# A change to a kernel

A Trainium2 kernel in Tile. Each change is traced through the code before it is run; then its result is given, and at the end why.

## The inputs

From the reference program:

~~~python
D_MODEL = 1024
BATCH = 1
SEQ = 512
DEPTH = 1
POOL_WIDTH = D_MODEL // 2
POOL_WINDOWS = (2, 4, 8, 16)
N_POOL_GROUPS = len(POOL_WINDOWS)
POOL_GROUP = POOL_WIDTH // N_POOL_GROUPS
N_HEADS = 8
HEAD_DIM = 64
ATTN_WIDTH = N_HEADS * HEAD_DIM
MOBA_BLOCK = 256
MOBA_TOPK = 3
Q_CHUNK = 32
D_FF = 4 * D_MODEL
N_BRANCHES = 2
IN_WIDTH = POOL_WIDTH + 3 * ATTN_WIDTH + N_BRANCHES * D_MODEL
EPS = 1e-6
NEG = -1e30
DEPTH_2 = 2
N_MIXERS = 2
N_DIFF_LAYERS = (DEPTH_2 + 1) // 2
N_SWA_LAYERS = DEPTH_2 // 2
DIFF_HEADS = 8
DIFF_HEAD_DIM = D_MODEL // DIFF_HEADS // 2
DIFF_Q_BLOCK = 128
SWA_Q_HEADS = 16
SWA_KV_HEADS = 4
SWA_GROUP = SWA_Q_HEADS // SWA_KV_HEADS
SWA_HEAD_DIM = D_MODEL // SWA_Q_HEADS
WINDOW = 128
SWA_BLOCK = WINDOW
ROPE_DIM = 64
ROPE_THETA = 10000.0
D_FF_2 = 2816
CONV_WIDTH = 3
PLE_DIM = 256
_drawn_inputs = setup_inputs
def setup_inputs(seed=0):
    out = dict(first_inputs(seed))
    for name, value in second_inputs(seed + 1).items():
        if name != "x":
            out[name + "_2"] = value
    return out
def setup_inputs(seed=0):
    import zlib
    import numpy as np
    out = dict(_drawn_inputs(seed))
    spreads = {}
    factors = {'norm_mix_pre': 3.202,
     'b_gate': 25.634,
     'pool_scale': 11.615,
     'norm_mix_post': 11.205,
     'norm_mlp_pre': 17.527,
     'norm_mlp_post': 13.638,
     'ple_norm_2': 52.101,
     'diff_lambda_2': 5.525,
     'diff_subln_2': 9.155,
     'swa_sinks_2': 29.904,
     'ffn_conv_b_2': 14.106,
     'attn_norm_2': 2.691,
     'ffn_norm_2': 5.331}
    for name, (base, spread) in spreads.items():
        noise = np.random.default_rng([zlib.crc32(name.encode()), seed]).standard_normal(out[name].shape)
        drawn = base * np.exp(spread * noise) if base else spread * noise
        out[name] = __import__('jax').numpy.asarray(drawn.astype(out[name].dtype))
    for name, factor in factors.items():
        out[name] = (out[name] * factor).astype(out[name].dtype)
    return out
~~~

## The kernel

This version passes the check below. Parts that the changes do not touch are left out, as marked.

~~~python
import numpy as np
from contextlib import ExitStack
import concourse.bass as bass
import concourse.tile as tile
from concourse import mybir
F32 = mybir.dt.float32
F32R = mybir.dt.float32r
I32 = mybir.dt.int32
AF = mybir.ActivationFunctionType
OP = mybir.AluOpType
AX = mybir.AxisListType
PSUM = bass.MemoryType.PSUM
S = 512
D = 1024
KT = D // 128
NT = S // 128
# ... lines 17 to 26 left out
class Net:
    def __init__(self, tc, a, out, ctx, stop=None):
        self.tc, self.nc, self.a, self.out, self.ctx, self.stop = tc, tc.nc, a, out, ctx, stop
        pool = lambda *p, **k: ctx.enter_context(tc.tile_pool(*p, **k))
        self.const = pool(name="const", bufs=1)
        self.wp = pool(name="wp", bufs=3)
        self.up = pool(name="up", bufs=1)
        self.hp = pool(name="hp", bufs=1)
        self.ps = pool(name="ps", bufs=1, space=PSUM)
# ... lines 36 to 38 left out
        self.marks = set()
        self.consts()
    def mm_ps(self, shape=(128, S)):
        banks = (("mm", 2), ("sc", 2), ("mm", 2), ("sc", 2), ("pv", 1))[:self.wide]
        self.bank = (self.bank + 1) % len(banks)
        tag, bufs = banks[self.bank]
        return self.ps.tile(list(shape), F32, name=tag, tag=tag, bufs=bufs)
    def sc_ps(self, shape=(128, S)):
        return self.ps.tile(list(shape), F32, name="sc", tag="sc", bufs=2)
    def pv_ps(self, shape=(128, S)):
        return self.ps.tile(list(shape), F32, name="pv", tag="pv", bufs=1)
    def st_ps(self, shape=(128, S)):
        return self.ps.tile(list(shape), F32, name="st", tag="st", bufs=1)
    def tr_ps(self, shape=(128, S)):
        return self.ps.tile(list(shape), F32, name="tr", tag="tr", bufs=2)
# ... lines 54 to 63 left out
        hi = self.wp.tile(shape, F32R, name="whi", tag="whi", bufs=4)
# ... lines 65 to 72 left out
    def stage(self, w, k0, kt, c0, nc_):
        st = self.wp.tile([128, kt, nc_], F32, name="wst", tag="wst", bufs=2)
        self.nc.sync.dma_start(st, w[k0 * 128:(k0 + kt) * 128, c0:c0 + nc_].rearrange("(k p) n -> p k n", p=128))
# ... lines 76 to 79 left out
        nc.tensor.matmul(ps, ah, bh, start=first, stop=False)
        nc.tensor.matmul(ps, ah, bl, start=False, stop=False)
        nc.tensor.matmul(ps, al, bh, start=False, stop=last)
    def tiles(self, w, k0, kt, cols):
        for i in range(0, len(cols), 2):
            pair = cols[i:i + 2]
            if len(pair) == 2 and pair[1] != pair[0] + 128:
                st = self.wp.tile([128, kt, 256], F32, name="wst", tag="wst", bufs=2)
# ... lines 88 to 90 left out
            else:
                st = self.stage(w, k0, kt, pair[0], 128 * len(pair))
            for j in range(len(pair)):
                yield self.w_split(st[:, :, j * 128:(j + 1) * 128], [128, kt, 128])
    def linear_steps(self, w, x, cols, evac, k0=0, group=1, order=None, ready=None):
# ... lines 96 to 100 left out
        while n < len(cols):
# ... lines 102 to 105 left out
            for i, k in enumerate(order):
                if ready and n == 0:
                    yield ready(k)
                for j in range(m):
                    wh, wl = ahead[j]
                    self.mm3(ps[j], (wh[:, k, :], wl[:, k, :]), x[k], i == 0, i == kt - 1)
                    yield 648.0
            ahead = ahead[m:]
            for j in range(m):
                evac(n + j, ps[j])
            n += m
# ... lines 117 to 124 stand in the diff
                if state["held"] not in self.marks:
                    return None
                state["held"] = None
            while True:
                try:
                    r = next(lin)
                except StopIteration:
                    state["end"] = True
                    return None
                if isinstance(r, float):
                    return r
                if r not in self.marks:
                    state["held"] = r
                    return None
        def run(until):
            nonlocal l
            while l < until:
                r = advance()
                if r is None:
# ... lines 144 to 160 stand in the diff
        nc, a, const = self.nc, self.a, self.const
        self.ident = const.tile([128, 128], F32, name="ident")
        ji = const.tile([128, 128], F32, name="ji")
        nc.gpsimd.iota(ji, pattern=[[1, 128]], base=0, channel_multiplier=-1,
                       allow_small_or_imprecise_dtypes=True)
        nc.vector.tensor_scalar(self.ident, ji, 0.0, None, op0=OP.is_equal)
        self.rows = const.tile([128, 128], F32, name="rows")
        nc.gpsimd.memset(self.rows, 0.0)
        self.cols = const.tile([128, 128], F32, name="cols")
# ... lines 170 to 178 left out
        self.ones = const.tile([128, 2], F32, name="ones")
        nc.vector.memset(self.ones[:, 0:1], 1.0 / D)
        nc.vector.memset(self.ones[:, 1:2], 1.0 / 128)
    def load_cols(self, names):
# ... lines 183 to 187 left out
            n0, n1 = min(n0, n), max(n1, n + src.shape[0])
        ps = self.tr_ps((128, 128))
        nc.tensor.transpose(ps, self.rows, self.ident)
        nc.vector.tensor_copy(self.cols[:, n0:n1], ps[:, n0:n1])
    def c(self, name, i):
        j = self.col[name][0] + i
# ... lines 194 to 202 stand in the diff
            inv = rt.tile([128, 2], F32, name="inv")
            nc.scalar.dma_start(inv, a["rope_const"])
            ang = rt.tile([128, S], F32, name="ang")
            nc.vector.tensor_copy(ang, pos)
            nc.vector.tensor_scalar(ang, ang, inv[:, 0:1], None, op0=OP.mult)
            self.cos = self.dr.tile([128, S], F32, name="cos")
            self.sin = self.dr.tile([128, S], F32, name="sin")
            magic = 1.5 * 2.0 ** 23
            c1 = 6.28125
            c2 = 2 * np.pi - 6.28125
            kk = rt.tile([128, S], F32, name="kk")
            for dst, shift, add in ((self.sin, 0.0, 0.0), (self.cos, 0.25, np.pi / 2)):
                nc.vector.tensor_scalar(kk, ang, 1.0 / (2 * np.pi), shift, op0=OP.mult, op1=OP.add)
                nc.vector.tensor_scalar(kk, kk, magic, None, op0=OP.add)
                nc.vector.tensor_scalar(kk, kk, -magic, None, op0=OP.add)
                r = rt.tile([128, S], F32, name="red", tag="red")
                nc.vector.scalar_tensor_tensor(r, kk, -c1, ang, op0=OP.mult, op1=OP.add)
                nc.vector.scalar_tensor_tensor(r, kk, -c2, r, op0=OP.mult, op1=OP.add)
                nc.vector.tensor_scalar(r, r, float(add), float(np.float32(3.1415925)), op0=OP.add, op1=OP.min)
                nc.vector.tensor_scalar(r, r, float(np.float32(-3.1415925)), None, op0=OP.max)
                nc.scalar.activation(r, r, AF.Sin, scale=inv[:, 1:2] if dst is self.sin else 1.0)
                nc.scalar.dma_start(dst, r)
    def rsqrt(self, x, y, tmp):
        nc = self.nc
        nc.vector.tensor_scalar(y.bitcast(I32), x.bitcast(I32), -0.5, RSQRT_SEED, op0=OP.mult, op1=OP.add)
        for _ in range(3):
            nc.vector.scalar_tensor_tensor(tmp, y, -0.5, y, op0=OP.mult, op1=OP.mult)
            nc.vector.tensor_tensor(tmp, tmp, x, op=OP.mult)
            nc.vector.scalar_tensor_tensor(y, tmp, 1.5, y, op0=OP.add, op1=OP.mult)
    def col_stats(self, acc, which):
        ps = self.st_ps((128, NT))
# ... lines 234 to 237 left out
    def bcast(self, col):
        ps = self.st_ps()
        for t in range(NT):
            self.nc.tensor.transpose(ps[:, t * 128:(t + 1) * 128], col[:, t:t + 1].to_broadcast([128, 128]), self.ident)
# ... lines 242 to 244 left out
    def sq_add(self, src, fast=False):
# ... lines 246 to 249 left out
        else:
# ... lines 251 to 253 left out
            eng.tensor_tensor(self.acc, self.acc, sq, op=OP.add)
    def rstd(self, wide=True):
        nc = self.nc
        ps = self.col_stats(self.acc, 0)
# ... lines 258 to 260 left out
        nc.vector.tensor_scalar(x, ps, EPS, None, op0=OP.add)
# ... lines 262 to 267 left out
    def u_tiles(self):
        self.u = [(self.up.tile([128, S], F32R, name="uh%d" % k, tag="uh%d" % k),
                   self.up.tile([128, S], F32R, name="ul%d" % k, tag="ul%d" % k)) for k in range(KT)]
    def pre(self, n, src, gain, gi, fast=False):
# ... lines 272 to 274 left out
        self.split(src, *self.u[n], scale=self.c(gain, gi * KT + n))
        self.sq_add(src, fast or n == KT - 1)
    def load_x(self):
        nc = self.nc
        x = self.a["x"].rearrange("b (t p) d -> p (b t) d", p=128)
        self.h = [self.hp.tile([128, S], F32, name="h%d" % n, tag="h%d" % n) for n in range(KT)]
        with self.tc.tile_pool(name="xp", bufs=1) as xp:
# ... lines 282 to 287 left out
            for n in range(KT):
                ps = self.tr_ps()
                for t in range(NT):
                    nc.tensor.transpose(ps[:, t * 128:(t + 1) * 128], xt[:, t, n * 128:(n + 1) * 128], self.ident)
# ... lines 292 to 297 left out
    def pool_branch(self, win, R):
# ... lines 299 to 301 left out
        with self.tc.tile_pool(name="pb", bufs=1) as pb:
# ... lines 303 to 311 left out
            def evac_p(g, ps):
# ... lines 313 to 317 left out
                for lvl in range(g + 1):
# ... lines 319 to 321 left out
                    nc.gpsimd.tensor_tensor(s2[:, 16:], s[:, 16:], s[:, 16 - sh:16 + S - sh], op=OP.add)
                    s = s2
                y = pb.tile([128, S], F32, name="py", tag="py", bufs=2)
# ... lines 325 to 343 left out
            self.linear(win, self.u, [2048 + n * 128 for n in range(KT)], evac_g)
            def evac_y(n, ps):
                nc.vector.tensor_tensor(m[n], m[n], ps, op=OP.mult)
            self.linear(self.a["w_branch_pool"][0], ysp, [n * 128 for n in range(KT)], evac_y)
    def v_steps(self, w, c0, Rcol, dst, x):
        st = self.stage(w, 0, KT, c0, 256)
        wt = [self.w_split(st[:, 4 * i:4 * i + 4, :], [128, 4, 256]) for i in range(2)]
        for t in range(NT):
            ps = self.mm_ps((128, 256))
            for k in range(KT):
# ... lines 354 to 356 left out
                self.mm3(ps, (uh[:, tt], ul[:, tt]), (wh[:, k % 4, :], wl[:, k % 4, :]), k == 0, k == KT - 1)
                yield 330.0
            self.split(ps, *dst(t), scale=Rcol[:, t:t + 1])
    def moba(self, win, R, Rcol, P):
# ... lines 361 to 367 left out
        for j in range(2):
            nc.vector.tensor_copy(sel[:, j, :], self.ident[0:2, j:j + 1].to_broadcast([2, 256]))
        V = P.tile([128, NT, 2, 512], F32R, name="V")
        QK = {}
        def lin():
            for half in range(2):
                cc = slice(half * 256, (half + 1) * 256)
                yield from self.v_steps(win, 1536 + half * 256, Rcol, lambda t: (V[:, t, 0, cc], V[:, t, 1, cc]), self.u)
                if half == 0:
                    yield from qk(0)
            for i in range(1, 4):
                yield from qk(i)
            yield from self.linear_steps(win, self.u, [3072 + n * 128 for n in range(3)], self.evac_ga)
        def qk(i):
            def evac(n, ps):
                f = P.tile([128, S], F32, name="qkf%d" % n, tag="qkf%d" % n, bufs=1)
                nc.vector.tensor_tensor(f, ps, R, op=OP.mult)
                hi = P.tile([128, S], F32R, name="qkh%d" % n, tag="qkh%d" % n, bufs=2)
                lo = P.tile([128, S], F32R, name="qkl%d" % n, tag="qkl%d" % n, bufs=2)
                self.split(f, hi, lo, 0.125 if n == 0 else None)
                QK[i, n] = (f, hi, lo)
                if n:
                    km = P.tile([128, 2], F32, name="km", tag="km", bufs=2)
                    nc.gpsimd.memset(km, 0.0)
                    for j in range(2):
                        pp = slice(64 * j, 64 * j + 64)
                        nc.vector.reduce_sum(km[pp, j:j + 1], f[pp, :256], axis=AX.X)
                    QK[i, 2] = km
                    self.marks.add(("qk", i))
            return self.linear_steps(win, self.u, [512 + i * 128, 1024 + i * 128], evac)
# ... lines 398 to 405 left out
        MK, PR, TH = {}, {}, {}
        def scores(h, t):
            i, j = divmod(h, 2)
            pp = slice(64 * j, 64 * j + 64)
            (_, qh, ql), (_, kh, kl) = QK[i, 0], QK[i, 1]
            if t == 0:
                TH[h] = (P.tile([128, 13, 128], F32R, name="Th", tag="Th", bufs=2),
                         P.tile([128, 13, 128], F32R, name="Tl", tag="Tl", bufs=2))
                si = P.tile([128, 128], F32R, name="si", tag="si", bufs=2)
                nc.vector.tensor_scalar(si, self.ident, 2.0 ** -(h + 1), None, op0=OP.mult)
# ... lines 416 to 432 left out
        def flip(h, t):
            n = (t + 1) * 128
            p = PR[h, t]
            Th, Tl = TH[h]
            tp = self.tr_ps()
            for b in range(t + 1):
                nc.tensor.transpose(tp[:, b * 128:(b + 1) * 128], p[:, b * 128:(b + 1) * 128], self.ident)
            src = tp[:, :n].rearrange("p (b q) -> p b q", q=128)
            self.split(src, Th[:, t:t + 3 * t + 1:3, :], Tl[:, t:t + 3 * t + 1:3, :])
        def values(h):
            i, j = divmod(h, 2)
            pp = slice(64 * j, 64 * j + 64)
            Th, Tl = TH[h]
            ov = self.pv_ps((64, S))
            hs = slice(h * 64, h * 64 + 64)
            for b in range(NT):
                o0 = b * 4
                self.mm3(ov[:, b * 128:], (V[:, b, 0, hs], V[:, b, 1, hs]),
                         (Th[:, o0:o0 + NT - b, :], Tl[:, o0:o0 + NT - b, :]), b == 0, b == NT - 1)
            ah, al = self.ao[i]
# ... lines 453 to 458 stand in the diff
                        yield ("qk", h // 2)
                    if h % 2 == 0 and t == 1:
                        MK[h // 2] = gate(h // 2)
                    scores(h, t)
                    yield (0.2, 0.5, 0.8, 1.0)[t] * 1e3
                if 0 <= g - 2 < 32:
                    flip(*divmod(g - 2, 4))
                    yield ((g - 2) % 4 + 1) * 110.0
                if g >= 6 and (g - 6) % 4 == 0:
# ... lines 468 to 474 stand in the diff
        self.hd = [self.dr.tile([128, S], F32, name="hd%d" % n) for n in range(KT)]
        self.load_x()
        win = a["w_in"][0]
        Rcol, R = self.rstd()
        self.mp = self.h
        self.pool_branch(win, R)
        if self.stop == "pool":
            return self.mp
        with tc.tile_pool(name="b1a", bufs=1) as ba:
# ... lines 484 to 490 left out
            with tc.tile_pool(name="moba", bufs=1) as P:
# ... lines 492 to 494 left out
            with tc.tile_pool(name="b1m", bufs=1) as bm:
                mh = [(bm.tile([128, S], F32R, name="mh%d" % n), bm.tile([128, S], F32R, name="ml%d" % n))
                      for n in range(KT)]
                hr = [bm.tile([128, S], F32, name="hr%d" % n) for n in range(KT)]
                def evac_ya(n, ps):
                    t = self.ga[n]
                    with tc.issue_after(self.exp.ins):
                        nc.scalar.activation(t, t, AF.Sigmoid, bias=self.c("b_gate", KT + n))
                    nc.vector.tensor_tensor(t, t, ps, op=OP.mult)
                    nc.gpsimd.tensor_tensor(t, t, self.mp[n], op=OP.add)
                    self.split(t, *mh[n])
                for n in range(KT):
# ... lines 507 to 509 left out
                for n in range(KT):
                    nc.scalar.dma_start(hr[n], self.hd[n])
                self.sq_start()
                yt = self.mp
                def evac_o(n, ps):
                    nc.scalar.activation(yt[n], ps, AF.Copy, scale=self.c("norm_mix_post", n))
                    self.sq_add(ps, n == KT - 1)
                self.linear(a["w_out"][0], mh, [n * 128 for n in range(KT)], evac_o)
                self.post(yt, hr, "norm_mlp_pre", 0)
# ... lines 519 to 524 stand in the diff
                at = []
                def evac_up(n, ps):
                    t = M.tile([128, S], F32, name="t", tag="t", bufs=2)
                    nc.vector.scalar_tensor_tensor(t, ps, 0.0, R, op0=OP.max, op1=OP.mult)
                    s = M.tile([128, S], F32, name="s", tag="s", bufs=2)
                    nc.scalar.activation(s, t, AF.Square)
                    hi = M.tile([128, S], F32R, name="ah", tag="ah", bufs=12)
                    lo = M.tile([128, S], F32R, name="al", tag="al", bufs=12)
                    self.split(s, hi, lo)
                    at.append((hi, lo))
# ... lines 535 to 537 left out
                def evac_dn(n, ps):
                    if g == 0:
                        nc.scalar.activation(y[n], ps, AF.Copy)
                    else:
                        nc.vector.tensor_tensor(y[n], ps, y[n], op=OP.add)
                    if g == 3:
                        self.sq_add(y[n], n == KT - 1)
                        nc.scalar.activation(y[n], y[n], AF.Copy, scale=self.c("norm_mlp_post", n))
                self.linear(a["w_down"][0], at, [n * 128 for n in range(KT)], evac_dn, k0=g * 8)
            self.post(y, self.h, "attn_norm_2", 0)
    def post(self, y, h, gain, gi):
        nc = self.nc
        _, R = self.rstd()
        for n in range(KT):
            nc.vector.tensor_tensor(y[n], y[n], R, op=OP.mult)
            nc.gpsimd.tensor_tensor(self.h[n], h[n], y[n], op=OP.add)
            self.pre(n, self.h[n], gain, gi, fast=True)
    def rope(self, P, ps, cosR, sinR, hi, lo, scale=None):
# ... lines 556 to 564 left out
        nc.vector.tensor_tensor(x, x, sw, op=OP.add)
# ... lines 566 to 576 left out
    def diff(self):
# ... lines 578 to 580 left out
        with tc.tile_pool(name="diff", bufs=1) as P:
# ... lines 582 to 589 left out
            nlam = l2[:, 2:3]
            nc.vector.tensor_tensor(nlam, l2[:, 1:2], l2[:, 0:1], op=OP.subtract)
            nc.vector.tensor_scalar(nlam, nlam, -LAM_INIT, None, op0=OP.add)
            gs = l2[:, 3:4]
            nc.vector.tensor_scalar(gs, self.c("diff_subln_2", 0), 1.0 - LAM_INIT, None, op0=OP.mult)
            cosR, sinR = self.tables(P, R)
            o = [(P.tile([128, S], F32R, name="oh%d" % i), P.tile([128, S], F32R, name="ol%d" % i)) for i in range(KT)]
            QK, V, PR, TH, SUM, OV, Y = {}, {}, {}, {}, {}, {}, {}
            def lin():
                yield from qk(0)
                yield from vv(0)
                for h in range(1, KT):
                    yield from qk(h)
                    if h % 2 and h < 7:
                        yield from vv(h // 2 + 1)
                yield "scored"
                self.wide = 4
                yield from self.linear_steps(a["diff_w_o_2"][0], o, [n * 128 for n in range(KT)], evac_o, group=3,
                                             ready=lambda k: ("o", k))
            def qk(h):
                def evac(n, ps):
                    hi = P.tile([128, S], F32R, name="dh%d" % n, tag="dh%d" % n, bufs=2)
                    lo = P.tile([128, S], F32R, name="dl%d" % n, tag="dl%d" % n, bufs=2)
                    self.rope(P, ps, cosR, sinR, hi, lo, 0.125 if n == 0 else None)
                    QK[h, n] = (hi, lo)
                    if n:
                        self.marks.add(("dqk", h))
                return self.linear_steps(w, self.u, [h * 128, 1024 + h * 128], evac)
            def vv(i):
                V[i] = P.tile([128, NT, 2, 256], F32R, name="V", tag="V", bufs=2)
                yield from self.v_steps(w, 2048 + i * 256, Rcol, lambda t: (V[i][:, t, 0, :], V[i][:, t, 1, :]), self.u)
                self.marks.add(("dv", i))
            def scores(h, t):
# ... lines 623 to 641 left out
                nc.vector.scalar_tensor_tensor(pr[0], pr[1], st[:, 6:7], pr[0], op0=OP.mult, op1=OP.add)
                PR[h, t] = pr[0]
            def flip(h, t):
                half = t // 2
                if t % 2 == 0:
                    TH[h, half] = (P.tile([128, NT, 256], F32R, name="Th", tag="Th", bufs=2),
                                   P.tile([128, NT, 256], F32R, name="Tl", tag="Tl", bufs=2))
                Th, Tl = TH[h, half]
                p = PR[h, t]
                tp = self.tr_ps()
                for b in range(NT):
                    nc.tensor.transpose(tp[:, b * 128:(b + 1) * 128], p[:, b * 128:(b + 1) * 128], self.ident)
                cs = slice((t % 2) * 128, (t % 2) * 128 + 128)
                self.split(tp.rearrange("p (b q) -> p b q", q=128), Th[:, :, cs], Tl[:, :, cs])
            def values(h, half):
                vs = slice((h % 2) * 128, (h % 2) * 128 + 128)
                if half == 0:
                    OV[h] = self.pv_ps()
                Th, Tl = TH[h, half]
                vt = V[h // 2]
                for b in range(NT):
                    self.mm3(OV[h][:, half * 256:half * 256 + 256], (vt[:, b, 0, vs], vt[:, b, 1, vs]),
                             (Th[:, b, :], Tl[:, b, :]), b == 0, b == NT - 1)
                if half:
                    of = P.tile([128, S], F32, name="of", tag="of", bufs=1)
# ... lines 667 to 670 left out
            def stats(h):
# ... lines 672 to 676 left out
                nc.vector.tensor_tensor(x, x, ms, op=OP.add)
                self.rsqrt(x, y, tt)
                Y[h] = y
            def norm(h):
                of = OV[h][0]
                rb = self.bcast(Y[h])
                nc.vector.scalar_tensor_tensor(of, of, gs, rb, op0=OP.mult, op1=OP.mult)
# ... lines 684 to 689 stand in the diff
                            yield ("dqk", h)
                        scores(h, t)
                        if g == 31:
                            self.marks.add("scored")
                        yield 1300.0
                    if 0 <= g - 1 < 32:
                        flip(*divmod(g - 1, 4))
                        yield 440.0
                    if g >= 3 and (g - 3) % 2 == 0 and (g - 3) // 2 < 16:
                        h, half = divmod((g - 3) // 2, 2)
                        yield ("dv", h // 2)
                        values(h, half)
                        yield 1310.0
                    if g >= 6 and (g - 6) % 4 == 0:
                        stats((g - 6) // 4)
                        yield 850.0
                    if g >= 7 and (g - 7) % 4 == 0:
                        norm((g - 7) // 4)
                        yield 440.0
                    if g >= 8 and (g - 8) % 4 == 0:
                        self.marks.add(("o", (g - 8) // 4))
            def evac_o(n, ps):
# ... lines 712 to 718 stand in the diff
        w = a["swa_w_qkv_2"][0]
        Rcol, R = self.rstd()
        HQ = 16
# ... lines 722 to 727 stand in the diff
            z = P.tile([128, 384], F32, name="pr", tag="pr", bufs=5)
            nc.gpsimd.memset(z, 0.0)
            nc.gpsimd.affine_select(z, z, pattern=[[1, 384]], compare_op=OP.is_ge, fill=NEG, base=0,
                                    channel_multiplier=-1)
            nc.gpsimd.affine_select(band, z, pattern=[[-1, 384]], compare_op=OP.is_ge, fill=NEG, base=256,
                                    channel_multiplier=1)
# ... lines 734 to 736 left out
            o = [(P.tile([128, S], F32R, name="oh%d" % i), P.tile([128, S], F32R, name="ol%d" % i)) for i in range(KT)]
            V = P.tile([128, NT, 2, 256], F32R, name="V")
            K, Q, PR, TH, ST = [], {}, {}, {}, {}
# ... lines 740 to 745 left out
            def q_steps(g, j):
                st = self.wp.tile([128, KT, 2, 2, 64], F32, name="wst", tag="wst", bufs=2)
                for s in range(2):
                    c0 = (g * 8 + s * 4 + 2 * j) * 64
                    nc.sync.dma_start(st[:, :, s].rearrange("p k a b -> p k (a b)"),
                                      w[:, c0:c0 + 128].rearrange("(k p) n -> p k n", p=128))
                wt = []
                for i in range(2):
                    hi = self.wp.tile([128, KT, 2, 64], F32R, name="whi", tag="whi", bufs=4)
                    lo = self.wp.tile([128, KT, 2, 64], F32R, name="wlo", tag="wlo", bufs=4)
                    nc.scalar.activation(hi, st[:, :, :, i, :], AF.Copy)
                    nc.vector.tensor_tensor(lo, st[:, :, :, i, :], f32(hi), op=OP.subtract)
                    wt.append((hi, lo))
                for i in range(2):
                    hi, lo = wt[i]
                    ps = self.mm_ps()
                    for k in range(KT):
                        self.mm3(ps, (hi[:, k].rearrange("p a b -> p (a b)"), lo[:, k].rearrange("p a b -> p (a b)")),
                                 self.u[k], k == 0, k == KT - 1)
                        yield 648.0
                    qh = P.tile([128, S], F32R, name="qh", tag="qh", bufs=3)
                    ql = P.tile([128, S], F32R, name="ql", tag="ql", bufs=3)
                    self.rope(P, ps, cosR, sinR, qh, ql, 0.125)
                    Q[g, 2 * j + i] = (qh, ql)
                    self.marks.add(("sq", g, 2 * j + i))
            def lin():
                yield from self.linear_steps(w, self.u, [1024, 1152], evac_k)
                yield from q_steps(0, 0)
                yield from self.v_steps(w, 1280, Rcol, lambda t: (V[:, t, 0, :], V[:, t, 1, :]), self.u)
                for g, j in ((0, 1), (1, 0), (1, 1)):
                    yield from q_steps(g, j)
                yield "scored2"
                self.wide = 4
                yield from self.linear_steps(a["swa_w_o_2"][0], o, [n * 128 for n in range(KT)], evac_o, group=3,
                                             order=[0, 1, 2, 3, 4, 6, 5, 7], ready=lambda k: ("so", k))
            def span(t):
                return max(t - 1, 0), min(t + 2, NT)
            def scores(n, t):
                g, s, i = heads[n]
                h = g * 8 + s * 4 + i
                pp = slice(64 * s, 64 * s + 64)
                (qh, ql), (kh, kl) = Q[g, i], K[g]
                if t == 0:
                    TH[n] = (P.tile([128, 11, 128], F32R, name="Th", tag="Th", bufs=2),
                             P.tile([128, 11, 128], F32R, name="Tl", tag="Tl", bufs=2))
                    ST[n] = P.tile([128, 5, NT], F32, name="st", tag="st", bufs=3)
                st = ST[n]
                b0, b1 = span(t)
                w_ = (b1 - b0) * 128
                qs = slice(t * 128, t * 128 + 128)
                ks = slice(b0 * 128, b1 * 128)
                ps = self.sc_ps()
# ... lines 798 to 804 stand in the diff
                nc.scalar.activation(p[:, :w_], sc, AF.Exp, bias=st[:, 1, t:t + 1], accum_out=st[:, 2, t:t + 1])
                PR[n, t] = p
                if t % 2:
                    ts = slice(t - 1, t + 1)
                    nc.scalar.activation(st[:, 3, ts], st[:, 1, ts], AF.Exp, bias=sink[:, h:h + 1])
                    nc.vector.tensor_tensor(st[:, 4, ts], st[:, 2, ts], st[:, 3, ts], op=OP.add)
                    nc.vector.reciprocal(st[:, 4, ts], st[:, 4, ts])
                    for t_ in (t - 1, t):
                        b0, b1 = span(t_)
                        p = PR[n, t_]
                        nc.gpsimd.tensor_scalar(p[:, :(b1 - b0) * 128], p[:, :(b1 - b0) * 128], st[:, 4, t_:t_ + 1], 1.0,
                                                op0=OP.mult, op1=OP.mult)
            def flip(n, t):
                Th, Tl = TH[n]
                b0, b1 = span(t)
                p = PR[n, t]
                tp = self.tr_ps()
                for b in range(b1 - b0):
                    nc.tensor.transpose(tp[:, b * 128:(b + 1) * 128], p[:, b * 128:(b + 1) * 128], self.ident)
                d0 = 2 * b0 + t
                d1 = d0 + 2 * (b1 - b0 - 1) + 1
                self.split(tp[:, :(b1 - b0) * 128].rearrange("p (b q) -> p b q", q=128), Th[:, d0:d1:2, :],
                           Tl[:, d0:d1:2, :])
            def values(n):
# ... lines 829 to 831 left out
                Th, Tl = TH[n]
# ... lines 833 to 835 left out
                for b in range(NT):
                    t0, t1 = span(b)
                    o0 = 2 * b + t0
                    self.mm3(ov[:, t0 * 128:t1 * 128], (V[:, b, 0, vs], V[:, b, 1, vs]),
                             (Th[:, o0:o0 + t1 - t0, :], Tl[:, o0:o0 + t1 - t0, :]), False, b == NT - 1)
                oh, ol = o[h // 2]
                po = slice((h % 2) * 64, (h % 2) * 64 + 64)
# ... lines 843 to 849 stand in the diff
                            yield ("sq", heads[n][0], heads[n][2])
                        scores(n, t)
# ... lines 852 to 862 stand in the diff
                            done.append((g + 2, {7: (0, 1, 2, 3), 11: (4, 6), 15: (5, 7)}[n]))
                    for when, ks in done:
                        if when == g:
                            for k in ks:
                                self.marks.add(("so", k))
                for _, ks in done:
                    for k in ks:
                        self.marks.add(("so", k))
            def evac_o(n, ps):
# ... lines 872 to 878 stand in the diff
        _, R = self.rstd()
        wu, wd = a["ffn_w_up_2"][l], a["ffn_w_down_2"][l]
        with tc.tile_pool(name="ffn", bufs=1) as P:
            cc = P.tile([128, 4, 2 * FT2], F32, name="cc")
            for i in range(4):
                rows = P.tile([2 * FT2, 128], F32, name="crow", tag="crow", bufs=2)
# ... lines 885 to 887 left out
                nc.tensor.transpose(ps, rows, self.ident[:2 * FT2, :2 * FT2])
                nc.vector.tensor_copy(cc[:, i, :], ps)
            y = [P.tile([128, S], F32, name="y%d" % n) for n in range(KT)]
            groups = [8, 8, 6]
            f0 = 0
            for gi, gn in enumerate(groups):
                at = []
                gt = {}
                def conv(ps, ft):
# ... lines 897 to 902 left out
                    nc.vector.scalar_tensor_tensor(v, u[:, 0:S], cc[:, 0, ft:ft + 1], v, op0=OP.mult, op1=OP.add)
                    nc.vector.scalar_tensor_tensor(v, u[:, 2:S + 2], cc[:, 2, ft:ft + 1], v, op0=OP.mult, op1=OP.add)
                    return v
                def evac(j, ps, f):
# ... lines 907 to 910 left out
                    else:
# ... lines 912 to 916 left out
                        at.append((hi, lo))
# ... lines 918 to 921 left out
                def evac_dn(n, ps):
                    if gi == 0:
                        nc.scalar.activation(y[n], ps, AF.Copy)
                    elif gi == 1:
                        nc.vector.tensor_tensor(y[n], ps, y[n], op=OP.add)
                        nc.gpsimd.tensor_tensor(self.h[n], self.h[n], y[n], op=OP.add)
                    else:
                        nc.vector.tensor_tensor(self.h[n], ps, self.h[n], op=OP.add)
                        self.pre(n, self.h[n], "ple_norm_2", l)
                self.linear(wd, at, [n * 128 for n in range(KT)], evac_dn, k0=f0)
                f0 += gn
    def ple(self, l):
        nc, tc, a = self.nc, self.tc, self.a
        with tc.tile_pool(name="ple", bufs=1) as P:
# ... lines 936 to 938 left out
            for k in range(2):
                ps = self.tr_ps()
                for t in range(NT):
                    nc.tensor.transpose(ps[:, t * 128:(t + 1) * 128], pt[:, t, k * 128:(k + 1) * 128], self.ident)
# ... lines 943 to 951 left out
            self.linear(a["ple_w_proj_2"][l], pp, [n * 128 for n in range(KT)], evac_p)
# ... lines 953 to 955 left out
            def evac_g(n, ps):
# ... lines 957 to 961 left out
                nc.vector.tensor_tensor(h, h, t, op=OP.add)
                if l:
                    self.sq_add(h, n == KT - 1)
# ... lines 965 to 967 left out
                    for t_ in range(NT):
                        nc.tensor.transpose(tp[:, t_ * 128:(t_ + 1) * 128], g[:, t_ * 128:(t_ + 1) * 128], self.ident)
                    nc.vector.tensor_copy(ot[:, :, n * 128:(n + 1) * 128], tp.rearrange("p (t q) -> p t q", q=128))
            self.linear(a["ple_w_gate_2"][l], self.u, [n * 128 for n in range(KT)], evac_g)
            if l == 0:
                for n in range(KT):
# ... lines 974 to 977 left out
                if t % 2:
                    nc.scalar.activation(ot[:, t], ot[:, t], AF.Copy, scale=y[:, t:t + 1])
                else:
                    nc.vector.tensor_scalar(ot[:, t], ot[:, t], y[:, t:t + 1], None, op0=OP.mult)
                (nc.sync if t % 2 == 0 else nc.scalar).dma_start(self.out[0, t * 128:(t + 1) * 128, :], ot[:, t])
    def run(self):
# ... lines 984 to 990 stand in the diff
                return self.h
            self.ffn(l)
            if self.stop == "ffn%d" % l:
                return self.h
            self.ple(l)
            if self.stop == "ple%d" % l:
                return self.h
def build(tc, a, out, stop=None):
    with ExitStack() as ctx:
        net = Net(tc, a, out, ctx, stop)
        r = net.run()
# ... lines 1002 to 1009 left out
def rope_const():
    inv = 10000.0 ** (-np.arange(0, 64, 2, dtype=np.float64) / 64)
    c = np.empty((128, 2), np.float32)
# ... lines 1013 to 1016 left out
def kernel(**inputs):
    import concourse.bacc as bacc
    from concourse.bass_utils import run_bass_kernel_spmd
    nc = bacc.Bacc("TRN2", target_bir_lowering=False, num_devices=1)
    arrays = {n: np.ascontiguousarray(inputs[n]) for n in _INS}
# ... lines 1022 to 1029 left out
~~~

## The check

Each version is built for the chip and then run in the instruction-level simulator with its race detector on. The run must end, and the outputs must be finite and agree with the reference within bounds. A version can fail by a data race, a semaphore race, a deadlock, NaN or inf, wrong values, a read of memory that it has not written, or a refusal by the build. The simulator fills memory that was never written with NaN and refuses most reads of bytes that still belong to an earlier tile. Tile gives a tile its slot at its first write; tiles of one tag take their slots in the order in which the code first writes them, while other ready work may be reordered; a deadlock over slots is found when the kernel is built.

## Change 1, to the kernel above

~~~diff
--- before.py
+++ after.py
@@ -117,8 +117,9 @@
     def linear(self, w, x, cols, evac, k0=0):
         for _ in self.linear_steps(w, x, cols, evac, k0):
             pass
-    def weave(self, att, lin, t_att, t_lin, lead):
-        a = l = 0.0
+    def weave(self, att, lin, pace):
+        l = 0.0
+        at, us = zip(*pace)
         state = {"held": None, "end": False}
         def advance():
             if state["held"] is not None:
@@ -144,17 +145,21 @@
                     return
                 l += r
         self.wide = 5
-        run(lead)
+        run(us[0] * 1e3)
         self.wide = 1
+        stage = part = 0.0
         for r in att:
+            if isinstance(r, int):
+                stage, part = r, 0.0
+                continue
             if not isinstance(r, float):
                 while r not in self.marks:
                     d = advance()
                     assert d is not None or r in self.marks, r
                     l += d or 0.0
                 continue
-            a += r
-            run(lead + (t_lin - lead) * min(1.0, a / t_att))
+            part = min(part + 0.35, 0.9)
+            run(float(np.interp(stage + part, at, us)) * 1e3)
         run(1e12)
         assert state["end"]
     def consts(self):
@@ -194,9 +199,6 @@
         return self.cols[:, j:j + 1]
     def late_consts(self):
         nc, a = self.nc, self.a
-        const = self.ctx.enter_context(self.tc.tile_pool(name="c2", bufs=1))
-        self.identr = const.tile([128, 128], F32R, name="identr")
-        nc.vector.tensor_copy(self.identr, self.ident)
         with self.tc.tile_pool(name="rt", bufs=1) as rt:
             pos = rt.tile([128, S], I32, name="pos")
             nc.scalar.dma_start(pos, a["positions_2"].to_broadcast([128, S]))
@@ -453,6 +455,7 @@
             self.split(ov, ah[pp, :], al[pp, :])
         def att():
             for g in range(36):
+                yield g
                 if g < 32:
                     h, t = divmod(g, 4)
                     if h % 2 == 0 and t == 0:
@@ -468,7 +471,7 @@
                     values((g - 6) // 4)
                     yield 1800.0
         with tc.manual_schedule(engines={mybir.EngineType.PE}):
-            self.weave(att(), lin(), 32 * 625 + 80 * 110 + 8 * 1800, 20.7e3 + 41.5e3 + 15.5e3, 33e3)
+            self.weave(att(), lin(), [(0, 37), (5, 44), (21, 64), (36, 78)])
         self.wide = 5
     def block1(self):
         nc, tc, a = self.nc, self.tc, self.a
@@ -519,6 +522,7 @@
         if self.stop == "b1mix":
             return self.h
         with tc.tile_pool(name="mlp", bufs=1) as M:
+            self.late_consts()
             _, R = self.rstd()
             y = [M.tile([128, S], F32, name="y%d" % n) for n in range(KT)]
             for g in range(FF1 // 1024):
@@ -684,6 +688,7 @@
                 self.split(of, *o[h])
             def att():
                 for g in range(37):
+                    yield g
                     if g < 32:
                         h, t = divmod(g, 4)
                         if t == 0:
@@ -712,7 +717,7 @@
                 nc.vector.tensor_tensor(self.h[n], ps, self.h[n], op=OP.add)
                 self.pre(n, self.h[n], "ffn_norm_2", 0)
             with tc.manual_schedule(engines={mybir.EngineType.PE}):
-                self.weave(att(), lin(), 32 * 1740 + 16 * 1310 + 8 * 1290, 124e3 + 13.6e3, 40e3)
+                self.weave(att(), lin(), [(0, 45), (26, 125), (31, 125), (36, 139)])
             self.wide = 5
     def swa(self):
         nc, tc, a = self.nc, self.tc, self.a
@@ -722,6 +727,8 @@
         with tc.tile_pool(name="swa", bufs=1) as P:
             sink = P.tile([128, HQ], F32, name="sink")
             nc.scalar.dma_start(sink, a["swa_sinks_2"].to_broadcast([128, HQ]))
+            identr = P.tile([128, 128], F32R, name="identr")
+            nc.vector.tensor_copy(identr, self.ident)
             nsink = P.tile([128, HQ], F32, name="nsink")
             nc.vector.tensor_scalar(nsink, sink, -1.0, None, op0=OP.mult)
             band = P.tile([128, 384], F32R, name="band")
@@ -798,7 +805,7 @@
                 sc = ps[:, :w_]
                 c0 = (b0 - t + 1) * 128
                 self.mm3(sc, (qh[pp, qs], ql[pp, qs]), (kh[pp, ks], kl[pp, ks]), True, False)
-                nc.tensor.matmul(sc, self.identr, band[:, c0:c0 + w_], start=False, stop=True)
+                nc.tensor.matmul(sc, identr, band[:, c0:c0 + w_], start=False, stop=True)
                 nc.vector.reduce_max(st[:, 0, t:t + 1], sc, axis=AX.X, negate=True)
                 nc.vector.tensor_scalar(st[:, 1, t:t + 1], st[:, 0, t:t + 1], nsink[:, h:h + 1], None, op0=OP.min)
                 p = P.tile([128, 384], F32, name="pr", tag="pr", bufs=5)
@@ -843,7 +850,8 @@
                 self.split(ov, oh[po, :], ol[po, :])
             def att():
                 done = []
-                for g in range(68):
+                for g in range(69):
+                    yield g
                     if g < 64:
                         n, t = divmod(g, 4)
                         if t == 0 and n % 2 == 0:
@@ -852,11 +860,11 @@
                         if g == 63:
                             self.marks.add("scored2")
                         yield (640.0, 880.0, 880.0, 640.0)[t] * 0.75
-                    if 0 <= g - 3 < 64:
-                        flip(*divmod(g - 3, 4))
+                    if 0 <= g - 4 < 64:
+                        flip(*divmod(g - 4, 4))
                         yield 270.0
-                    if g >= 7 and (g - 7) % 4 == 0:
-                        n = (g - 7) // 4
+                    if g >= 8 and (g - 8) % 4 == 0:
+                        n = (g - 8) // 4
                         values(n)
                         yield 1850.0
                         if n in (7, 11, 15):
@@ -872,7 +880,7 @@
                 nc.vector.tensor_tensor(self.h[n], ps, self.h[n], op=OP.add)
                 self.pre(n, self.h[n], "ffn_norm_2", 1)
             with tc.manual_schedule(engines={mybir.EngineType.PE}):
-                self.weave(att(), lin(), 64 * 840 + 16 * 1850, 62.2e3 + 12e3, 40e3)
+                self.weave(att(), lin(), [(0, 41), (44, 63), (63, 63), (68, 77)])
             self.wide = 5
     def ffn(self, l):
         nc, tc, a = self.nc, self.tc, self.a
@@ -984,7 +992,6 @@
         r = self.block1()
         if r is not None or self.stop == "b1":
             return r or self.h
-        self.late_consts()
         for l in range(2):
             (self.diff, self.swa)[l]()
             if self.stop == "attn%d" % l:
~~~

### Trace

1. Hunks in order.
- `weave` takes `pace`; `linear` work is advanced by `np.interp(stage + part, at, us)`; att may yield ints.
- `late_consts` loses pool `c2` and `identr`, and its call moves into the `mlp` pool.
- MoBA: `yield g`, pace `[(0, 37), (5, 44), (21, 64), (36, 78)]`.
- diff: `yield g`, pace `[(0, 45), (26, 125), (31, 125), (36, 139)]`.
- swa: a local `identr`; flip at g-4, values from g=8, 69 trips; pace `[(0, 41), (44, 63), (63, 63), (68, 77)]`.

2. Yield types. `yield g` is an int; costs such as `... * 110.0`, `1310.0` and `(...)[t] * 0.75` are floats; marks are tuples or strings. The three branches in `weave` separate them. Lin is read by `advance`, which tests only for floats. `zip(*pace)` gives increasing `at`. This dispatch is sound.

3. `late_consts`. It uses `self.cols`-independent tiles in pool `rt` and writes `self.cos`/`self.sin` into `self.dr`, which already serves `self.hd` in `block1`. `rt` holds five 2 KiB-class tags at most, nested and freed; growth is small. The readers (`tables` in diff and swa) come later. `identr` is written by `tensor_copy(identr, self.ident)` in swa, with dtype F32R as before, ahead of every `scores`. Both names have a writer.

4. swa lag. Does `pr` with bufs=5 hold a four-trip lag? `scores` at g needs the slot of score g-5, flipped in trip g-1. At g=5 score 0 was flipped in trip 4. `z` takes the first slot and is read only for `band`. The last flip is at g=67 (score 63), the last values at g=68, n=15. `Th`, bufs=2: TH[n+2] is first written in flip at g=4n+12, values(n) runs at 4n+8. The `done` entry for n=15 is (70, ...) and is marked after the loop. No slot runs short here.

5. swa pace. Lin: k 10368, q(0,0) to 20736, V to 31296, q(0,1) to 41664, q(1,0) to 52032, q(1,1) to 62400. The lead of 41e3 stops at 41016, so three `qh` tiles exist, bufs=3. Q[0,3] is emitted in trip 1 or 2 and its slot frees after scores at g=7. Does PE stall meanwhile? The next lin tile, q(1,0) i=0, takes an `mm` slot, and i=1 starts only past 46848, stage 11.7. No PE instruction before g=7 needs the held bank.

6. MoBA pace. Lin: V half 10560, qk(0) 20928, V half 31488, qk(1) 41856, and so on. The lead of 37e3 stops at 37320, nine steps into qk(1), so `evac(0)` of qk(1) writes `qkf0` (bufs=1) before `gate(0)` at g=1. If gate reads the old `f` (its body is left out), that write waits for it, and its PSUM tile is held. Before gate(0), PE only has further steps of the already opened col 1 and scores(0,0). At trip 7.7 evac(2,0) similarly precedes gate(1) at g=9, but the next new `mm` tile comes after 52224, stage 11.6. No certain cycle on the printed lines; gate's own bank is not shown.

7. diff pace, lin positions. Each `qk` is 16*648 = 10368, each `vv` 32*330 = 10560. qk(0) 10368, vv(0) 20928, qk(1) 31296, vv(1) 41856, qk(2) 52224, qk(3) 62592, vv(2) to 73152. The lead of 45e3 stops at 45096 in qk(2). V[0] and V[1] therefore fill both slots of `tag="V", bufs=2` before att begins.

8. When may V[2] be written? It needs V[0]'s slot. Readers of V[0] are `values(h, half)` with `vt = V[h // 2]`, h = 0 and 1. The last, (1,1), has (g-3)//2 = 3, so g=9.

9. When is V[2] emitted? The slope is 80/26 = 3.077 thousand per trip. Tile t=0 ends at 62592 + 8*330 = 65232, t=1 at 67872. In trip 6 the limits are 6.35 -> 64538, 6.7 -> 65615, 6.9 -> 66231, so the split of t=0 is emitted in trip 6, at the second limit. In trip 7: 7.35 -> 67615, reaching l = 67872 (16 steps); 7.7 -> 68692, so the generator is resumed, emits the split of t=1, calls `mm_ps` for t=2 and issues its first steps in trip 7.

10. Which banks? At this point of att `self.wide = 1`, so `banks` is only `("mm", 2)`. V t=0 and t=1 occupy both `mm` slots, each released only after `self.split(ps, *dst(t), ...)` has read it. That split writes into `V[2]` directly as its destination. The body of `split` is left out; the call gives it `ps`, the V slices and a column of `Rcol` as its only buffers.

11. Close the loop. PE is under `manual_schedule(engines={PE})`, read here as PE keeping code order. Its order is: matmuls of V[2] t=0, t=1, then t=2 in trip 7, then scores at g=8 and g=9, then values(1,1) in trip 9. The t=2 matmul needs an `mm` slot; the slot needs a split; the split needs V[0]'s slot; that needs values(1,1), which stands behind t=2 on PE. This is a cycle, and reordering DVE or ACT work does not open it.

12. The same place under the removed schedule: slope 97.6/86.96 = 1.122, limit 67872 needs a > 24.8e3. Summed a is 7830 after g=3, 18700 after g=7, 23490 after g=9, so t=2 came in trip 10, behind values(1,1). The difference is real and comes from the pace.

13. A second instance: vv(3) starts at 93888, its t=2 past 99168. At 17.7 the limit is 99461, still ahead of `values(3,1)` in trip 17, which is the last reader of V[1]. The same cycle would form again.

14. Weighing. The swa lag, `identr` and `late_consts` hold on the printed lines. MoBA's early `qkf0` rests on unseen gate lines. The diff pace puts a third V tile's matmul on PE before the reader that frees V[0], a slot cycle that would be found when the kernel is built. The remaining doubt is whether the unseen `split` or the builder's handling of PE order lets the PSUM tile go early. The forecast is a deadlock in `diff`.

Verdict before the run: it deadlocks (chance of passing: 17 in 100).

### Result

The version deadlocked.

~~~text
DeadlockException: Deadlock detected!
Tile whi_6805 (needed by I-6807, InstActivation from kernel.py::70) is waiting for a slot of tag 'whi' (without tag= or offset=, a tile's tag is its name) of pool 'wp' (bufs=4); all of that tag's slots are held by whi_6316, whi_6320, whi_6572, whi_6576.
Tile wst_7278 (needed by I-7279, InstDMACopy from kernel.py::89) is waiting for a slot of tag 'wst' (without tag= or offset=, a tile's tag is its name) of pool 'wp' (bufs=2); all of that tag's slots are held by wst_6802, wst_7020.
Tile V_6313 (needed by I-6374, InstActivation from kernel.py::60) is waiting for a slot of tag 'V' (without tag= or offset=, a tile's tag is its name) of pool 'diff' (bufs=2); all of that tag's slots are held by V_5628, V_5836.
Tile mm_6450 (needed by I-6451, InstMatmult from kernel.py::80) is waiting for a slot of tag 'mm' (without tag= or offset=, a tile's tag is its name) of pool 'ps' (bufs=2); all of that tag's slots are held by mm_6324, mm_6376.
If the tiles on a line above must be live at the same time, raise bufs= for their tag or give some of them another tag.
  line 1033, in kernel: with tile.TileContext(nc, **TILE) as tc:
~~~

## Trying a fix

Steps 9 to 11 found it: `V_6313` is V[2], barred by V[0] and V[1] (`V_5628`, `V_5836`); `mm_6324` and `mm_6376` are its t=0 and t=1, `mm_6450` its t=2. The `whi` and `wst` waits likely follow. Step 13's second instance needs the same cure.

~~~diff
--- before.py
+++ after.py
@@ -718,5 +718,5 @@
                 self.pre(n, self.h[n], "ffn_norm_2", 0)
             with tc.manual_schedule(engines={mybir.EngineType.PE}):
-                self.weave(att(), lin(), [(0, 45), (26, 125), (31, 125), (36, 139)])
+                self.weave(att(), lin(), [(0, 45), (10, 67), (26, 125), (31, 125), (36, 139)])
             self.wide = 5
     def swa(self):
~~~

At 9.7, the last limit before `values(1,1)`, the pace gives 66340, short of 67872; at 17.7 it gives 94912, short of 99168. Both third V tiles then follow the freeing reader on PE. The `dqk` and `dv` marks still come in time or force their work. The steeper slope after trip 10 keeps `dh` writes behind their readers. What remains is a fault in swa that this deadlock hid, though its printed counts hold. Chance of passing: 86 in 100.

The patched version passed the check.

The run confirms the cure for the check: with the point (10, 67) the build orders every tile and the outputs agree. It does not show the instance at `vv(3)` as a fault of its own, and the patched version was not run on a chip. The patch gives up some linear work woven before trip 10. The order still rests on pace numbers, with no mark behind it. The passing run met no fault in `swa` either. Before trip 10 the first `dh` writes of `QK[2]` and `QK[3]` are emitted in trips 1 and 5, ahead of the last readers of their slots in trips 3 and 7, but the next `mm` tile after each pair is opened only behind those readers.

## Why change 1 failed

The deciding rule is slot at first write, stated with the check: a tile takes its slot at its first write, so the split that writes the new V tile waits for the old one's last reader while it keeps its PSUM slot, and the third `mm` tile's matmul, which stands ahead of that reader in PE's order, cannot start. Before the change only the slower pace protected `bufs=2`; no mark in `lin()` tied V[2] to `values(1, 1)`.

On a chip. The build stops while the instructions are being ordered, so no program exists and nothing reaches a chip.

The trace in hindsight. The forecast of a deadlock in `diff` was right. Steps 8 to 11 decided it, and the passing run of the patched version, which moves only the pace, agrees with them.

The counts 45096, 62592, 67872, 68692, 23490 and 99461 recompute.

Step 10 rested on the left-out body of `split`, and step 11 on reading `manual_schedule` as code order. The held `mm` and `V` tiles bear both out, so the closing doubt about an early release is settled.

Step 13's second instance is sound by arithmetic, but no run met it alone; in the patched version 17.7 gives 94912, below 99168. Step 6 leaned on the unseen gate; no MoBA tile stands in the message, and the patched version passed with that pace unchanged. The trace did not examine the `dh` and `dl` slots; no such tile is listed as waiting.

To carry over. When a pace change issues woven matmuls earlier on an engine kept in code order, find for each small-`bufs` tag the trip of the new tile's first write and of the old tile's last reader. Then count how many PSUM tiles can wait before an instruction ahead of that reader is blocked.
